# A change to a kernel

A Trainium2 kernel in Tile. Each change is traced through the code before it is run; then its result is given, and at the end why.

## The inputs

From the reference program:

~~~python
D_MODEL = 2048
BATCH = 1
SEQ = 256
DEPTH = 1
DEC_BATCH = 8
DEC_SEQ = 8
PAST_LEN = 2048
PAGE_SIZE = 128
D_MIX = 2 * D_MODEL
GATE_WIDTH = D_MIX // 2
GATE_HEADS = 16
GATE_HEAD_DIM = GATE_WIDTH // GATE_HEADS
CHUNK = 128
SSM_WIDTH = D_MIX - GATE_WIDTH
SSM_HEAD_DIM = 64
SSM_HEADS = SSM_WIDTH // SSM_HEAD_DIM
SSM_GROUPS = 4
SSM_STATE = 128
SSM_CONV = 4
SSM_CHUNK = 128
SSM_CONV_DIM = SSM_WIDTH + 2 * SSM_GROUPS * SSM_STATE
IN_DIM = 2 * GATE_WIDTH + SSM_WIDTH + SSM_CONV_DIM + SSM_HEADS
D_FF = 11 * D_MODEL // 4
FFN_CONV = 3
EPS = 1e-6
kernel_name = "hybrid_chunkmlp_ssd_convffn_step"
_drawn_inputs = setup_inputs
def setup_inputs(seed: int = 0) -> dict:
    key = jax.random.key(seed)
    ks = jax.random.split(key, 32)
    nrm = jax.random.normal
    f32 = jnp.float32
    dt0 = jnp.exp(jax.random.uniform(ks[12], (DEPTH, SSM_HEADS), f32, np.log(1e-3), np.log(1e-1)))
    return {
        "x_prompt": nrm(ks[0], (BATCH, SEQ, D_MODEL), f32),
        "x_sample": nrm(ks[1], (DEC_BATCH, DEC_SEQ, D_MODEL), f32),
        "state_ssm": 0.1 * nrm(ks[2], (DEPTH, DEC_BATCH, SSM_HEADS, SSM_HEAD_DIM, SSM_STATE), f32),
        "state_ssm_conv": nrm(ks[3], (DEPTH, DEC_BATCH, SSM_CONV - 1, SSM_CONV_DIM), f32),
        "state_ffn_conv": nrm(ks[4], (DEPTH, DEC_BATCH, FFN_CONV - 1, 2 * D_FF), f32),
        "norm_mix_pre": 1.0 + 0.1 * nrm(ks[5], (DEPTH, D_MODEL), f32),
        "w_in": nrm(ks[6], (DEPTH, D_MODEL, IN_DIM), f32) * D_MODEL ** -0.5,
        "gate_ln_g": 1.0 + 0.1 * nrm(ks[7], (DEPTH, GATE_WIDTH), f32),
        "gate_ln_b": 0.01 * nrm(ks[8], (DEPTH, GATE_WIDTH), f32),
        "gate_w_s": nrm(ks[9], (DEPTH, GATE_HEADS, CHUNK, CHUNK), f32) * CHUNK ** -0.5,
        "gate_b_s": 1.0 + 0.1 * nrm(ks[10], (DEPTH, GATE_HEADS, CHUNK), f32),
        "ssm_conv_w": nrm(ks[11], (DEPTH, SSM_CONV, SSM_CONV_DIM), f32) * SSM_CONV ** -0.5,
        "ssm_conv_b": 0.01 * nrm(ks[13], (DEPTH, SSM_CONV_DIM), f32),
        "ssm_dt_bias": dt0 + jnp.log(-jnp.expm1(-dt0)),
        "ssm_a_log": jnp.log(jax.random.uniform(ks[14], (DEPTH, SSM_HEADS), f32, 1.0, 16.0)),
        "ssm_d": 1.0 + 0.1 * nrm(ks[15], (DEPTH, SSM_HEADS), f32),
        "ssm_norm_w": 1.0 + 0.1 * nrm(ks[16], (DEPTH, SSM_WIDTH), f32),
        "w_out": nrm(ks[17], (DEPTH, D_MIX, D_MODEL), f32) * D_MIX ** -0.5,
        "norm_mix_post": 1.0 + 0.1 * nrm(ks[18], (DEPTH, D_MODEL), f32),
        "norm_ffn_pre": 1.0 + 0.1 * nrm(ks[19], (DEPTH, D_MODEL), f32),
        "ffn_w_up": nrm(ks[20], (DEPTH, D_MODEL, 2 * D_FF), f32) * D_MODEL ** -0.5,
        "ffn_conv_w": nrm(ks[21], (DEPTH, FFN_CONV, 2 * D_FF), f32) * FFN_CONV ** -0.5,
        "ffn_conv_b": 0.01 * nrm(ks[22], (DEPTH, 2 * D_FF), f32),
        "ffn_w_down": nrm(ks[23], (DEPTH, D_FF, D_MODEL), f32) * D_FF ** -0.5,
        "norm_ffn_post": 1.0 + 0.1 * nrm(ks[24], (DEPTH, D_MODEL), f32),
    }
def setup_inputs(seed=0):
    import zlib
    import numpy as np
    out = dict(_drawn_inputs(seed))
    spreads = {}
    factors = {'gate_ln_b': 5.747, 'ssm_conv_b': 3.861, 'ffn_conv_b': 6.964}
    for name, (base, spread) in spreads.items():
        noise = np.random.default_rng([zlib.crc32(name.encode()), seed]).standard_normal(out[name].shape)
        drawn = base * np.exp(spread * noise) if base else spread * noise
        out[name] = __import__('jax').numpy.asarray(drawn.astype(out[name].dtype))
    for name, factor in factors.items():
        out[name] = (out[name] * factor).astype(out[name].dtype)
    return out
~~~

## The kernel

This version passes the check below. Parts that the changes do not touch are left out, as marked.

~~~python
from contextlib import ExitStack, contextmanager, nullcontext
import concourse.bass as bass
import concourse.tile as tile
from concourse import mybir
from concourse._compat import with_exitstack
from concourse.masks import make_block_diagonal, make_identity, make_lower_triangular, make_upper_triangular
F32 = mybir.dt.float32
F32R = mybir.dt.float32r
I32 = mybir.dt.int32
AF = mybir.ActivationFunctionType
ALU = mybir.AluOpType
PSUM = bass.MemoryType.PSUM
DRAM = bass.MemoryType.DRAM
P = 128
NP = 256
NB, TS = 8, 8
NS = NB * TS
NT = NP + NS
D = 2048
KD = D // P
DFF = 5632
NF = DFF // P
NH = 32
EPS = 1e-6
EARLY = 10
D_COL = 4 * KD + 120 + 8 * NF
# ... lines 27 to 36 left out
):
    nc = tc.nc
    act, dve, pool, pe, sp = nc.scalar, nc.vector, nc.gpsimd, nc.tensor, nc.sync
    w_in, w_out, ffn_w_up, ffn_w_down = w_in[0], w_out[0], ffn_w_up[0], ffn_w_down[0]
    cp = ctx.enter_context(tc.tile_pool(name="cp", bufs=1))
    dr = ctx.enter_context(tc.tile_pool(name="dr", bufs=1, space=DRAM))
    wp = ctx.enter_context(tc.tile_pool(name="wp", bufs=3))
    tp = ctx.enter_context(tc.tile_pool(name="tp", bufs=2))
    mm = ctx.enter_context(tc.tile_pool(name="mm", bufs=4, space=PSUM))
    ms = ctx.enter_context(tc.tile_pool(name="ms", bufs=4, space=PSUM))
    def misc(name):
        return ms.tile([P, 512], F32, tag="ms", name=name)
    ident = cp.tile([P, P], F32, name="ident")
    with tc.high_priority(offset=200000):
        make_identity(nc, ident)
    ones = cp.tile([P, P], F32, name="ones")
    with tc.high_priority(offset=300000):
        dve.memset(ones, 1.0)
        ps = misc("early")
        for _ in range(EARLY):
            pe.matmul(ps[:, :P], ones, ones, start=True, stop=True)
    upper = cp.tile([P, P], F32, name="upper")
    later = cp.tile([P, P], F32, name="later")
    bd2 = cp.tile([P, P], F32, name="bd2")
    bsel = cp.tile([P, 4], F32, name="bsel")
    upper_s = cp.tile([P, NS], F32, name="upper_s")
    cmask = cp.tile([P, NB, 32], F32, name="cmask")
# ... lines 64 to 80 left out
    prm = cp.tile([P, cols.shape[1]], F32, name="prm")
    def col(i):
        return prm[:, i:i + 1]
    def first():
        return tc.high_priority(offset=200000)
    slab_load, split_after, both, rounded = [], [None], [], []
    def slab(src, half=0, begins=False):
        n = src.shape[2]
        with tc.high_priority(offset=100000):
            m = n * src.shape[1]
            if not half:
                both[:] = [wp.tile([P, 1024], F32 if i == 0 else F32R, tag=t, name=t, bufs=3) for i, t in enumerate(("wraw", "whi", "wlo"))]
# ... lines 93 to 101 left out
        def block(k, c, width=P):
            o = k * n + c * width
            return hi[:, o:o + width], lo[:, o:o + width]
        return block
    def by_tokens(ps, x, xs, w, halves, first, last, by_part=False):
        chunks = [(x[i][:, P * c:P * c + P], wi, ps[c][g], g) for c in range(2) for g in halves for i, wi in ((0, 0), (1, 0), (0, 1))]
        both_parts = [(xs, 0, ps[2][g], g) for g in halves]
        high = [(xs[:, :NS], 1, ps[2][g][:NS], g) for g in halves]
        if by_part:
            todo = [p for i in range(2) for p in chunks[i::3]] + both_parts + chunks[2::3] + high
        else:
            todo = chunks + [p for pair in (zip(high, both_parts) if last else zip(both_parts, high)) for p in pair]
        for at, (xi, wi, out, g) in enumerate(todo):
            begins, ends = (out.shape[0] == P and not any(p[2] is out for p in ps_) for ps_ in (todo[:at], todo[at + 1:]))
            made = pe.matmul(out, xi, w[g][wi], start=first and begins, stop=last and ends)
        part_last[:] = [made.ins]
    def banks(name):
        return [[pool_.tile([P, 512], F32, tag=tag, name=name) for _ in range(2)] for pool_, tag in ((mm, "mm"), (mm, "mm"), (ms, "ms"))]
    def accumulate(ps, w, xhi, xlo, first, last):
        whi, wlo = w
        made_so_far[0] += 3
        pe.matmul(ps, whi, xhi, start=first, stop=False)
        pe.matmul(ps, whi, xlo, start=False, stop=False)
        last_made[0] = pe.matmul(ps, wlo, xhi, start=False, stop=last).ins
        return last_made[0]
    def rows_of(w, k0, nk, c0, n):
        return w[k0 * P:(k0 + nk) * P, c0:c0 + n].rearrange("(k p) n -> p k n", p=P)
    hT, part_last = [None, None], []
    bg, side, due, made_so_far, last_made = [], [], {}, [0], [None]
    def advance(tasks, task):
        try:
            need = next(task) or (0, 0)
            due[task] = made_so_far[0] + need[0], need[1]
            return True
        except StopIteration:
            tasks.remove(task)
            return False
    def tick(room=10000):
        def may(task):
            at, least = due.get(task, (0, 0))
            return made_so_far[0] >= at and room >= least
        for task in list(side):
            if may(task):
                advance(side, task)
        while bg and may(bg[0]):
            if advance(bg, bg[0]):
                return
    def finish(task):
        while task in side:
            advance(side, task)
        while task in bg:
            advance(bg, bg[0])
    def project(w, c0, evac, width=512, spare=False, late=None, quiet=0, ready=None, after=None, ahead=1, rate=1, more=None, held=None):
        nb = width // P
        ps = [misc(f"ps_{c0}_{j}") if spare else mm.tile([P, 512], F32, tag="mm", name=f"ps_{c0}_{j}") for j in range(nb)]
# ... lines 157 to 204 left out
    def parts_of(nb):
        return (slice(0, P), slice(P, NT)) if nb == KD - 1 else (slice(0, NT),)
    def chunk_out(w, ck, hi, lo, begins, done=None, rate=1, apart=False):
        for nb in range(KD):
            if nb % 2 == 0:
                wb = slab(rows_of(w, 4 * ck, 4, P * nb, 256))
            ps = mm.tile([P, 512], F32, tag="mm", name=f"pd_{ck}_{nb}")
            for k in range(4):
                made = accumulate(ps[:, :NT], wb(k, nb % 2), hi[:, k, :], lo[:, k, :], k == 0, k == 3)
            with first():
                if begins:
                    act.copy(acc[:, nb, :], ps[:, :NT])
                else:
                    for ts in parts_of(nb) if apart else (slice(0, NT),):
                        added_last[:] = [dve.tensor_tensor(out=acc[:, nb, ts], in0=acc[:, nb, ts], in1=ps[:, ts], op=ALU.add).ins]
            if done is not None:
                done(nb)
            if nb % 2 == 1:
                for _ in range(rate):
                    tick()
        pd_last.append(made)
    def rsqrt_of(ss, scale, n, rows=P, tiles=None):
        v, r, t = tiles or (tp.tile([P, n], F32, tag=f"rs_{i}{n}", name=f"rs_{i}", bufs=b)[:rows] for i, b in (("v", 2), ("r", 3), ("t", 2)))
        dve.tensor_scalar(out=v, in0=ss, scalar1=scale, scalar2=EPS, op0=ALU.mult, op1=ALU.add)
        dve.tensor_scalar(out=r.bitcast(I32), in0=v.bitcast(I32), scalar1=-0.5, scalar2=float(0x5F3759DF),
                          op0=ALU.mult, op1=ALU.add)
        for _ in range(3):
            dve.scalar_tensor_tensor(out=t, in0=v, scalar=-0.5, in1=r, op0=ALU.mult, op1=ALU.mult)
            dve.tensor_tensor(out=t, in0=t, in1=r, op=ALU.mult)
            ins = dve.scalar_tensor_tensor(out=r, in0=t, scalar=1.5, in1=r, op0=ALU.add, op1=ALU.mult).ins
        rsqrt_ins.append(ins)
        return r
    rsqrt_ins, sums_ins, spread_ins, rooted, low, high = [], [], [], [], [], []
    def rsqrt_by_root(rest, ps, scale, rows=P):
        v = tp.tile([P, 3], F32, tag="rs_v3", name="rs_v")[:rows]
        r = tp.tile([P, 3], F32, tag="rs_r3", name="rs_r", bufs=3)[:rows]
        t = tp.tile([P, 3], F32, tag="rs_t3", name="rs_t")[:rows]
        s = tp.tile([P, 3], F32, tag="rs_s3", name="rs_s")[:rows]
# ... lines 243 to 251 left out
    def token_sums(*sqs):
        ps = misc("tsum")
        for c, o in enumerate((0, P, NT - P)):
            for i, sq in enumerate(sqs):
                ins = pe.matmul(ps[:, c:c + 1], sq[:, o:o + P], ones[:, 0:1], start=i == 0, stop=i == len(sqs) - 1).ins
        sums_ins.append(ins)
        return ps[:, 0:3]
    def spread(r, out=None):
        ps = misc("spread")
        for c, o in ((2, NT - P), (0, 0), (1, P)):
            spread_ins.append(pe.transpose(ps[:, o:o + P], r[:, c:c + 1].to_broadcast([P, P]), ident).ins)
        if out is not None:
            act.copy(out, ps[:, :NT])
        return ps[:, :NT]
    SN = NT // 32
    def partial_sums(total, to):
        turned = tp.tile([P, NT], F32, tag="pv", name="turned", bufs=4)
        dve.transpose(out=turned, in_=total)
        small = tp.tile([P, NT], F32, tag="pv", name="small", bufs=4)
        part = small[:, 0:SN]
        dve.tensor_reduce(out=part, in_=turned.rearrange("p (s f) -> p s f", f=32), axis=mybir.AxisListType.X, op=ALU.add)
        sp.dma_start(to, part)
        return small
    def root_by_vector(small, parts, scale, out):
        total, v, r, t = (small[:, SN * i:SN * i + SN] for i in range(1, 5))
        four = small[:, 5 * SN:9 * SN].rearrange("p (i s) -> p i s", i=4)
        for q in range(4):
            sp.dma_start(four[32 * q:32 * q + 32], parts.rearrange("(i t) s -> t i s", i=4))
        dve.tensor_reduce(out=total, in_=four.rearrange("p i s -> p s i"), axis=mybir.AxisListType.X, op=ALU.add)
        rsqrt_of(total, scale, SN, tiles=(v, r, t))
        dve.transpose(out=out.rearrange("p (s f) -> p s f", f=32), in_=r.unsqueeze(2).to_broadcast([P, SN, 32]))
    def add_square(total, x, begins, adder=pool, place=("sq", 2)):
        if begins:
            act.activation(total, x, AF.Square)
        else:
            sq = tp.tile([P, NT], F32, tag=place[0], name="sq", bufs=place[1])
            act.activation(sq, x, AF.Square)
            adder.tensor_tensor(out=total, in0=total, in1=sq, op=ALU.add)
    def squares_of(total):
        one, held = [], []
        def step(nb):
            if nb < KD - 3:
                add_square(total, acc[:, nb, :], nb == 0)
                if nb == 0:
                    act.activation(tp.tile([P, 1], F32, name="root_there", bufs=1), total[:, 0:1], AF.Sqrt)
                return
            with first():
                if nb < KD - 1:
                    held.append(misc("sq_ps")[:, :NT])
                else:
                    one.append(tp.tile([P, NT], F32, tag="sq", name="sq", bufs=2))
# ... lines 303 to 307 left out
    dacs_d = dr.tile([NH, NT + NS], F32, name="dacs_d")
    tot_d = dr.tile([NH, NB], F32, name="tot_d")
    s1_d, x1_d = ([dr.tile([P, 512], F32, name=f"{n}_d{g}") for g in range(3)] for n in ("s1", "x1"))
    b_d = dr.tile([NT, 512], F32, name="b_d")
    ssq_d = [dr.tile([P, NT // 32], F32, name=f"ssq_d{i}") for i in range(4)]
    hp = ctx.enter_context(tc.tile_pool(name="hp", bufs=1))
    hT[0] = hp.tile([P, KD, NT], F32R, tag="h_hi", name="h_hi")
    hT[1] = hp.tile([P, KD, NT], F32R, tag="h_lo", name="h_lo")
    r1 = hp.tile([P, NT], F32, name="r1")
    acc = hp.tile([P, KD, NT], F32, name="acc_mix")
    d_col = prm[:, D_COL:D_COL + 16]
    bias_bc = cp.tile([P, NH], F32, name="bias_bc")
    a_bc = cp.tile([P, NH], F32, name="a_bc")
    prm_at = dict(zip(("norm", "sc", "fw0", "fw1", "fw2", "fb"),
                      ((0, KD, 2 * KD, 3 * KD), (4 * KD, 4 * KD + 96), *((4 * KD + 120 + 2 * NF * i,) for i in range(4)))))
    sst = cp.tile([P, 24, NB, 3], F32, name="sst")
    behind_r1, func_ins = [], []
    def params():
        with tc.issue_after(slab_load[-1]):
            sp.dma_start(prm, cols)
            sp.dma_start(sst, sconv)
    def with_r1_there():
        there = tp.tile([P, 1], F32, name="r1_there")
        behind_r1.append(pool.tensor_copy(there, r1[:, 0:1]).ins)
    def scaled(ps, func, out):
        ev = tp.tile([P, NT], F32, tag="pv", name="ev", bufs=4)
        with first():
            dve.tensor_tensor(out=ev, in0=ps[:, :NT], in1=r1, op=ALU.mult)
        func_ins.append(act.activation(out, ev, func).ins)
    def split(hi, lo, x, scale=None):
        if scale is None:
            act.copy(hi, x)
            made = dve.tensor_tensor(out=lo, in0=x, in1=hi.bitcast(F32), op=ALU.subtract)
        else:
            high.append(act.activation(hi, x, AF.Copy, scale=scale).ins)
            made = dve.scalar_tensor_tensor(out=lo, in0=x, scalar=scale, in1=hi.bitcast(F32), op0=ALU.mult, op1=ALU.subtract)
        return made.ins
    def out_parts(pool_, name):
        return (pool_.tile([P, 4, NT], F32R, tag=f"{name}hi", name=f"{name}hi"),
                pool_.tile([P, 4, NT], F32R, tag=f"{name}lo", name=f"{name}lo"))
    TOK = ((0, P), (P, P), (NP, NS))
    def by_token(ps, x, c):
        pe.transpose(ps, x[:, P * c:P * c + P], ident)
    def to_tokens(x, rows):
        for o in range(0, NT, NS):
            t = tp.tile([P, NT], F32, tag="pv", name="turned", bufs=4)[:, :4 * NS].rearrange("p (r f) -> p r f", r=2)
            dve.transpose(out=t.rearrange("p r (j f) -> p r j f", j=4), in_=x[:, :, o:o + NS].rearrange("p j (r t) -> p r j t", t=32))
            for i in range(4):
                pool.dma_start(rows[o:o + NS, P * i:P * i + P].rearrange("(r t) f -> t r f", t=32), t[32 * i:32 * i + 32])
            yield
    def in_order(ap):
        return ap.rearrange("p (i j f) -> p j i f", j=4, f=32)
    def fourfold(out, x, i):
        act.copy(out.rearrange("p k (q t) -> p k q t", q=4), x[:, :, NP + 32 * i:NP + 32 * i + 32].unsqueeze(2).to_broadcast([P, 4, 4, 32]))
        return out
    with ExitStack() as mctx:
        op = mctx.enter_context(tc.tile_pool(name="op", bufs=1))
        bT = op.tile([P, 4, NT], F32, name="bT")
        cT = op.tile([P, 4, NT], F32, name="cT")
        pts = op.tile([P, 24, 3], F32, name="pts")
        LP = 347
        def conv_proj(c0, k0, out, *room):
            def evac(j, ps):
# ... lines 371 to 373 left out
                else:
                    pad = op.tile([P, LP], F32, tag="pad", name="pad", bufs=3)
# ... lines 376 to 383 left out
                t = op.tile([P, LP], F32, tag="cv", name="cv", bufs=2)
# ... lines 385 to 396 left out
        def heads_in(g, *room):
            xs = op.tile([P, 4, NT], F32, tag="xs", name="xs", bufs=2)
            conv_proj(X0 + 512 * g, 4 * g, lambda j: xs[:, j, :], *room)
            return xs
        dt = op.tile([P, 5, NH], F32, name="dt")
        sums = op.tile([P, 3, NH], F32, name="sums")
        dec = op.tile([P, 5, NH], F32, name="dec")
        ed = op.tile([P, 4, 4], F32, name="ed")
        tote = op.tile([P, NH, NB], F32, name="tote")
        ps_dt = []
        def dt_columns(s):
            with tc.high_priority(offset=100000):
                raw = wp.tile([P, 1024], F32, tag="wraw", name="wraw_dt", bufs=3)
                sp.dma_start(raw.rearrange("p (k n) -> p k n", n=P), rows_of(w_in, 8 * s, 8, DT0 - 96, P))
            dve.tensor_tensor(out=w_dt[:, 8 * s:8 * s + 8], in0=raw.rearrange("p (k n) -> p k n", n=P)[:, :, 96:],
                              in1=pre[:, 8 * s:8 * s + 8].unsqueeze(2).to_broadcast([P, 8, NH]), op=ALU.mult)
        def dt_products():
            ps_dt.append(misc("ps_dt"))
            for kt in range(KD):
                q = slice(32 * (kt % 4), 32 * (kt % 4) + 32)
                pe.matmul(ps_dt[0][q, :NT], w_dt[:, kt], xf[:, kt, :], start=kt < 4, stop=kt >= KD - 4, tile_position=(0, q.start))
        def steps():
            dtf = op.tile([P, NT + NS + 2 * P], F32, tag="dtf", name="dtf", bufs=1)
# ... lines 420 to 431 left out
            e = op.tile([P, 5, NH], F32, name="sp_e")
            q = dec
            z2 = tp.tile([P, NT], F32, tag="pv", name="sp_z2", bufs=4)[:, :5 * NH].rearrange("p (c h) -> p c h", c=5)
# ... lines 435 to 452 left out
            sums_of = op.tile([P, NT + NS + 2 * P], F32, tag="dtf", name="sums_of", bufs=1)
# ... lines 454 to 481 left out
            totc = op.tile([NH, NB], F32, name="totc")
# ... lines 483 to 497 left out
        with tc.tile_pool(name="gp", bufs=1) as gp:
            vt = gp.tile([P, 3, D], F32, name="vt")
# ... lines 500 to 503 left out
            wS = gp.tile([P, 4, NB, TS], F32, name="wS")
            pool.memset(wS[NS:], 0.0)
            held = gp.tile([P, 1], F32, name="held")
            def load_x(k, n):
                cs = slice(KD + NT * k if k else 0, KD + NT * (k + n))
                act.dma_start(flat[:, cs], xT[:, cs])
# ... lines 510 to 515 left out
            def x_ready(k0, nk):
                with tc.high_priority(offset=100000), tc.issue_after(rounded[0]) if rounded else nullcontext():
                    for kt in range(k0, k0 + nk):
                        x = xf[:, kt, :]
                        x_split.append(act.activation(hT[0][:, kt, :], x, AF.Copy, scale=pre[:, kt:kt + 1]).ins)
                        dve.scalar_tensor_tensor(out=hT[1][:, kt, :], in0=x, scalar=pre[:, kt:kt + 1],
                                                 in1=hT[0][:, kt, :].bitcast(F32), op0=ALU.mult, op1=ALU.subtract)
                        if kt % 2 == 0 and kt < 10:
                            with tc.issue_after(x_split[-1]):
                                load_x(kt + 6, 2)
                        for i in range(2):
                            dve.tensor_copy(xs_two[kt // 8][:, kt % 8, NS * i:NS * i + NS], hT[i][:, kt, NP:])
            def x_squares(kt):
                sq = acc[:, kt:kt + 2, :]
                act.activation(sq, xf[:, kt:kt + 2, :], AF.Square)
                if kt:
                    dve.tensor_tensor(out=acc[:, 0:2, :], in0=acc[:, 0:2, :], in1=sq, op=ALU.add)
            def root():
                dve.tensor_tensor(out=acc[:, 0, :], in0=acc[:, 0, :], in1=acc[:, 1, :], op=ALU.add)
                ps = misc("tsum")
                for c in range(2):
                    pe.matmul(ps[:, c:c + 1], acc[:, 0, P * c:P * c + P], ones[:, 0:1], start=True, stop=True)
                for h in range(2):
                    pe.matmul(ps[64 * h:64 * h + 64, 2:3], acc[:, 0, NP:NT], ones[:, 0:1], start=True, stop=True, tile_position=(0, 64 * h))
                return rsqrt_of(ps[:, 0:3], 1.0 / D, 3)
            w_dt = op.tile([P, 4, NT], F32, tag="xs", name="w_dt", bufs=2).rearrange("p j n -> p (j n)")[:, :KD * NH]\
                .rearrange("p (k n) -> p k n", n=NH)
            xs_two = [gp.tile([P, 4, NT], F32R, tag="vf", name="xs_two", bufs=2).rearrange("p j n -> p (j n)")[:, :8 * P]
                      .rearrange("p (k n) -> p k n", n=P) for _ in range(2)]
            for n in range(2):
# ... lines 546 to 585 left out
                with first():
                    for c, g in ((0, 0), (0, 1), (1, 0), (1, 1), (2, 0), (2, 1)):
                        at, src = slice(0, NS if c == 2 else P), ps[c][g]
                        if c == 2:
                            src = acc[:, 2 + 2 * g:4 + 2 * g, :].rearrange("p k n -> p (k n)")[:NS, :512]
# ... lines 591 to 596 left out
            def layer_norm():
                mv = gp.tile([P, 3, 2], F32, name="mv")
                pool.memset(mv, 1.0)
                for c, (o, n) in enumerate(TOK):
                    st = gp.tile([P, 4, 6], F32, tag="bn", name="bn", bufs=2)
                    for q in range(4):
                        dve.bn_stats(st[:n, q, :], vt[:n, c, 512 * q:512 * q + 512])
                    dve.bn_aggr(mv[:n, c, :], st[:n].rearrange("p a b -> p (a b)"))
                    yield
                lr = rsqrt_of(mv[:, :, 1], 1.0, 3)
                rows = []
                def load(q):
                    cs = slice(512 * q, 512 * q + 512)
                    for name, src in (("lg", gate_ln_g), ("lb", gate_ln_b)):
                        rows.append(gp.tile([P, 512], F32, tag=name, name=name, bufs=2))
                        with tc.issue_after(behind_r1[0]):
                            pool.dma_start(rows[-1], src[0:1, cs].broadcast_to([P, 512]))
                load(0)
                load(1)
                yield
                for q in range(4):
                    for c, (o, n) in enumerate(TOK):
                        v = vt[:n, c, 512 * q:512 * q + 512]
                        dve.scalar_tensor_tensor(out=v, in0=v, scalar=mv[:n, c, 0:1], in1=rows[2 * q][:n], op0=ALU.subtract, op1=ALU.mult)
                        dve.scalar_tensor_tensor(out=v, in0=v, scalar=lr[:n, c:c + 1], in1=rows[2 * q + 1][:n], op0=ALU.mult, op1=ALU.add)
                        if c == 2 and q < 2:
                            load(q + 2)
                        yield
                act.dma_start(o_v_p[0, 0].rearrange("t h d -> t (h d)"), vt[:, 1, :])
                act.dma_start(o_v_s[0].rearrange("b t h d -> (b t) (h d)"), vt[:NS, 2, :])
            def gate_up(g):
                uf = gp.tile([P, 4, NT], F32, tag="vf", name="uf", bufs=2)
                project(w_in, U0 + 512 * g, lambda j, ps: scaled(ps, AF.Gelu, uf[:, j, :]))
                return uf
            def gate_mix(g, uf, res):
                wT = gp.tile([P, 4, P], F32, tag="wT", name="wT", bufs=1)
                w8 = gp.tile([NS, 4, TS], F32, tag="w8", name="w8", bufs=1)
                bs = gp.tile([P, 4, P], F32, tag="bs", name="bs", bufs=1)
                with tc.issue_after(behind_r1[0]):
                    pool.dma_start(wT, gate_wT[:, 4 * g:4 * g + 4, :])
                    pool.dma_start(w8, gate_w8[:, 4 * g:4 * g + 4, :])
                    pool.dma_start(bs, gate_b_s[0:1, 4 * g:4 * g + 4, :].broadcast_to([P, 4, P]))
                yield
                with tc.issue_after(rsqrt_ins[1]):
                    dve.tensor_tensor(out=wT, in0=wT, in1=upper.unsqueeze(1).to_broadcast([P, 4, P]), op=ALU.mult)
                    for j in range(4):
                        dve.tensor_tensor(out=wS[:NS, j], in0=w8[:, j].unsqueeze(1).to_broadcast([NS, NB, TS]),
                                          in1=upper_s[:NS].rearrange("p (b t) -> p b t", b=NB), op=ALU.mult)
                yield
                hi, lo = out_parts(hp, "o")
                res += hi, lo
                for j in range(4):
                    fs = slice(512 * g + P * j, 512 * g + P * j + P)
                    ps = misc("sg")
                    for c in range(2):
                        pe.matmul(ps[:, P * c:P * c + P], vt[:, c, fs], wT[:, j, :], start=True, stop=True)
                    pe.matmul(ps[:, NP:NT], vt[:, 2, fs], wS[:, j].rearrange("p b t -> p (b t)"), start=True, stop=True)
                    s = tp.tile([P, NT], F32, tag="ev", name="s", bufs=2)
                    dve.tensor_tensor(out=s[:, :NP].rearrange("p (c t) -> p c t", c=2),
                                      in0=ps[:, :NP].rearrange("p (c t) -> p c t", c=2),
                                      in1=bs[:, j, :].unsqueeze(1).to_broadcast([P, 2, P]), op=ALU.add)
                    dve.tensor_tensor(out=s[:, NP:].rearrange("p (b t) -> p b t", b=NB),
                                      in0=ps[:, NP:NT].rearrange("p (b t) -> p b t", b=NB),
                                      in1=bs[:, j, :TS].unsqueeze(1).to_broadcast([P, NB, TS]), op=ALU.add)
                    dve.tensor_tensor(out=s, in0=s, in1=uf[:, j, :], op=ALU.mult)
                    split(hi[:, j, :], lo[:, j, :], s)
                    if j % 2:
                        yield
            normed = layer_norm()
            bg.append(normed)
            rooms = [gp.tile([P, 4, NT], F32, tag="vf", name="room", bufs=2) for _ in range(2)]
            conv_proj(B0, 16, lambda j: bT[:, j, :], rooms[0])
            conv_proj(C0, 20, lambda j: cT[:, j, :], rooms[1])
            bg.append(tasks)
            b_turned = to_tokens(bT, b_d)
            bg.append(b_turned)
            b_raw = op.tile([P, 4, NT], F32, tag="xs", name="b_raw", bufs=2).rearrange("p j n -> p (j n)")
# ... lines 674 to 676 left out
            finish(b_turned)
            for c in range(2):
                pool.dma_start(b_raw[:, 512 * c:512 * c + 512], b_d[P * c:P * c + P])
            for g in range(4):
                res = []
                mix = gate_mix(g, uf, res)
                bg.append(mix)
                if g < 3:
                    uf = gate_up(g + 1)
                    finish(mix)
                    chunk_out(w_out, g, *res, g == 0)
            finish(mix)
            hi, lo = res
        with tc.tile_pool(name="sd", bufs=1) as sd:
            btok = sd.tile([P, 2, 512], F32, name="btok")
            bsp = sd.tile([P, 2, 512], F32R, name="bsp")
            shared = op.tile([P, NT + NS + 2 * P], F32, tag="dtf", name="cb_cms", bufs=1)
            cb, cms = shared[:, :NT + NS], shared[:, NT + NS:].rearrange("p (b i) -> p b i", b=NB)
            pool.tensor_copy(cb[:NS, :NS], ident[:NS, :NS])
            pool.tensor_copy(cb[NS:, NT:], ident[NS:, NS:])
            for c in range(2):
                act.copy(btok[:, c].rearrange("p (j i f) -> p j i f", j=4, f=32), in_order(b_raw[:, 512 * c:512 * c + 512]))
            b4 = [sd.tile([P, 512], F32, tag=tag, name="b4", bufs=n) for tag, n in (("s1", 1), ("xde", 2))]
            for i in range(2):
                o = NP + 32 * i
                sp.dma_start(b4[i], b_d[o:o + 32].unsqueeze(0).broadcast_to([4, 32, 512]))
            def b_of_samples():
                for i in range(2):
                    act.copy(bsp[:, i].rearrange("p (j i f) -> p j i f", j=4, f=32), in_order(b4[i]))
                    for rs in (slice(32, 64), slice(96, P)):
                        h = bsp[rs, i].rearrange("p (j i f) -> p j i f", j=4, f=32)
                        dve.tensor_tensor(out=h, in0=in_order(b4[i][rs]), in1=h.bitcast(F32), op=ALU.subtract)
            def load_state(g, i):
                st = [sd.tile([P, 512], F32, tag="st", name="st", bufs=6) for _ in range(2)]
                for h in range(2):
                    sp.dma_start(st[h], state_ssm[4 * h + i, g])
                return st
            sts_of = {g: [] for g in range(4)}
            def by_head(ap):
                return ap.rearrange("p (h d) -> p h d", d=64)
            x_of = {0: x0}
            rest, y_made = [], {}
            def ssd(g):
                xs = x_of[g]
                h0 = 8 * g
                bs = slice(P * g, P * g + P)
                def load_sums(j):
                    cs = sd.tile([P, 2, NT], F32, tag="cs", name="cs", bufs=3)
                    o = NS * (j // 2)
                    sp.dma_start(cs, dacs_d[h0 + 2 * j:h0 + 2 * j + 2, o:o + NT].unsqueeze(0).broadcast_to([P, 2, NT]))
                    return cs
                sts = sts_of[g]
                if g == 0:
                    sts += [load_state(0, i) for i in range(3)]
                st3 = [sd.tile([P, 2, NT], F32, tag="cs", name="st3", bufs=3).rearrange("p i n -> p (i n)")[:, :512] for _ in range(2)]
                for h in range(2):
                    sp.dma_start(st3[h], state_ssm[4 * h + 3, g])
                cs_of = {0: load_sums(0)}
                x4 = sd.tile([P, 2, 512], F32, tag="xsp", name="x4", bufs=1)
                for i in range(2):
                    fourfold(x4[:, i].rearrange("p (k n) -> p k n", n=P), xs, i)
                xdt = sd.tile([P, 3, 512], F32, tag="xdt", name="xdt", bufs=1)
                def times(out, ps, c, at=slice(0, P), h=slice(0, 8)):
                    n = h.stop - h.start
                    dve.tensor_tensor(out=by_head(out), in0=by_head(ps),
                                      in1=dt[at, c, h0 + h.start:h0 + h.stop].unsqueeze(2).to_broadcast([at.stop - at.start, n, 64]), op=ALU.mult)
                def decayed(i, c):
                    xde = sd.tile([P, 512], F32, tag="xde", name="xde", bufs=2)
                    pool.tensor_tensor(out=by_head(xde), in0=by_head(xdt[:, c, :]),
                                       in1=dec[:, i, h0:h0 + 8].unsqueeze(2).to_broadcast([P, 8, 64]), op=ALU.mult)
                    return xde
                def x_of_samples(i):
                    ps = misc("xt_ps")
                    for j in range(4):
                        by_token(ps[:, P * j:P * j + P], x4[:, i, P * j:P * j + P], 0)
                    return ps
                def samples_split(i, ps):
                    xq = sd.tile([P, 512], F32, tag="xde", name="xq", bufs=2)
                    times(xq, ps, 3 + i)
                    act.copy(xsp[:, i], xq)
                    dve.tensor_tensor(out=xsp[64:, i], in0=xq[64:], in1=xsp[64:, i].bitcast(F32), op=ALU.subtract)
                def samples_rows(i, ps):
                    for r in range(2):
                        at = slice(64 - 64 * r + 32 * i, 96 - 64 * r + 32 * i)
                        times(xdt[at, 2, 256 * r:256 * r + 256], ps[at, 256 * r:256 * r + 256], 2, at, slice(4 * r, 4 * r + 4))
                for c in range(2):
                    ps = misc("xt_ps")
# ... lines 764 to 775 left out
                dve.tensor_tensor(out=cb[:, NS:NT].rearrange("p (c t) -> p c t", c=2),
                                  in0=ps[:, :NP].rearrange("p (c t) -> p c t", c=2),
                                  in1=upper.unsqueeze(1).to_broadcast([P, 2, P]), op=ALU.mult)
                dve.tensor_tensor(out=cb[NS:, :NS], in0=ps[NS:, NP:NT], in1=upper_s[NS:], op=ALU.mult)
                dve.tensor_tensor(out=cb[:NS, NT:], in0=ps[:NS, NP:NT], in1=upper_s[:NS], op=ALU.mult)
                for hb in range(2):
                    dve.tensor_tensor(out=cms[:, 4 * hb:4 * hb + 4], in0=cmask[:, 4 * hb:4 * hb + 4],
                                      in1=cT[:, g, NP + 32 * hb:NP + 32 * hb + 32].unsqueeze(1).to_broadcast([P, 4, 32]),
                                      op=ALU.mult)
                if g == 0:
                    yield 48, 0
                    with tc.issue_after(last_made[0]):
                        b_of_samples()
                yield 48, 72
                ps_x = [x_of_samples(i) for i in range(2)]
                ps_s = misc("s1_ps")
                pe.matmul(ps_s, btok[:, 0, bs], x0d, start=True, stop=True)
                ps_yo = misc("yo_ps")
                def with_c(i, st):
                    for r in range(2):
                        for h in range(2):
                            row = 64 * r + 32 * h
                            pe.matmul(ps_yo[row:row + 32, :256], cms[:, 4 * h + i, :], st[h][:, 256 * r:256 * r + 256],
                                      start=i == 0, stop=i == 3, tile_position=(0, row))
                def picked(i):
                    bm = sd.tile([P, 2, P], F32R, tag="bm", name="bm", bufs=2)
                    act.activation(bm, bsp[:, :, bs].bitcast(F32), AF.Copy, scale=bsel[:, i:i + 1])
                    return bm
                def shrunk(i, st):
                    with first():
                        for h in range(2):
                            pool.tensor_tensor(out=by_head(st[h]), in0=by_head(st[h]),
                                               in1=tote[:, h0:h0 + 8, 4 * h + i:4 * h + i + 1].to_broadcast([P, 8, 64]), op=ALU.mult)
                def grown(st, bm):
                    for h in range(2):
                        ps = misc("up_ps")
                        made = pe.matmul(ps, bm[:, h], xsp[:, h], start=True, stop=True)
                        with first():
                            dve.tensor_tensor(out=st[h], in0=st[h], in1=ps, op=ALU.add)
                    return made.ins
                def store_state(i, st, by=act):
                    for h in range(2):
                        by.dma_start(o_ssm_s[4 * h + i, g], st[h])
                def yo_to_xdt():
                    for r in range(2):
                        at = slice(64 * r, 64 * r + 64)
                        dve.tensor_tensor(out=by_head(xdt[at, 2, 256 * r:256 * r + 256]), in0=by_head(ps_yo[at, :256]),
                                          in1=ed[at, g, :].unsqueeze(2).to_broadcast([64, 4, 64]), op=ALU.mult)
                bms = {}
                def end(i, by=act):
                    made = grown(sts[i], bms.pop(i))
                    store_state(i, sts[i], by)
                    return made
                for i in range(4):
                    with_c(i, sts[i] if i < 3 else st3)
                xsp = sd.tile([P, 2, 512], F32R, tag="xsp", name="xsp", bufs=1)
                s1 = sd.tile([P, 512], F32, tag="s1", name="s1", bufs=1)
                samples_split(0, ps_x[0])
                act.copy(s1, ps_s)
                yield 24, 0
                made = {}
                def places(hl):
                    return ((NS, P), (NS + P, P), (0, NS)) if hl < 4 else ((0, P), (P, P), (NP, NS))
                def decays(hl):
                    j, i = hl // 2, hl % 2
                    at = places(hl)
                    if i == 0:
                        cs = cs_of[j]
                        cpx = sd.tile([P, 2, P], F32, tag="cpx", name="cpx", bufs=2)
                        act.activation(cpx, cs[:, :, at[1][0]:at[1][0] + P], AF.Exp)
                        pool.tensor_tensor(out=cpx, in0=cpx, in1=cT[:, g, P:2 * P].unsqueeze(1).to_broadcast([P, 2, P]),
                                           op=ALU.mult)
                    else:
                        cs, cpx = made[hl - 1][1:]
                    m = cs[:, i]
                    for c, (o, n) in enumerate(at):
                        act.activation(m[:, o:o + n], m[:, o:o + n], AF.Relu, scale=-1.0, bias=sums[:, c, h0 + hl:h0 + hl + 1])
                    act.activation(m, m, AF.Exp, scale=-1.0)
                    o = NS * (hl // 4)
                    dve.tensor_tensor(out=m, in0=m, in1=cb[:, o:o + NT], op=ALU.mult)
                    made[hl] = m, cs, cpx
                def products(j):
                    ps = misc("y_ps")
                    pair = [(i, *made[2 * j + i]) for i in range(2)]
                    def both(cols, w, x, **flags):
                        for i, m, _, cpx in pair:
                            hl = 2 * j + i
                            pe.matmul(ps[64 * i:64 * i + 64, cols], w(hl), x(hl, m, cpx), tile_position=(0, 64 * i), **flags)
                    def hs(hl):
                        return slice(64 * hl, 64 * hl + 64)
                    c0, c1, sm = (slice(o, o + n) for o, n in places(2 * j))
                    both(slice(0, P), lambda hl: xdt[:, 0, hs(hl)], lambda hl, m, cpx: m[:, c0], start=True, stop=True)
                    both(slice(P, NP), lambda hl: xdt[:, 1, hs(hl)], lambda hl, m, cpx: m[:, c1], start=True, stop=False)
                    both(slice(P, NP), lambda hl: s1[:, hs(hl)], lambda hl, m, cpx: cpx[:, hl % 2, :], start=False, stop=True)
                    both(slice(NP, NT), lambda hl: xdt[:, 2, hs(hl)], lambda hl, m, cpx: m[:, sm], start=True, stop=True)
                    y_made[g] = j
                    y = xs[:, j, :]
# ... lines 873 to 881 left out
                for n in range(13 - e):
                    if n == 0:
                        samples_split(1, ps_x[1])
                    if n == 1:
                        for i in range(2):
                            samples_rows(i, ps_x[i])
                        yo_to_xdt()
                    if n in ends and not (n == 10 and g == 3):
                        end(ends[n])
                    for i in picks.get(n, ()):
# ... lines 892 to 895 left out
                    with tc.issue_after(last_made[0]):
                        for j in decays_of.get(n, ()):
                            cs_of[j] = load_sums(j)
                        if n in states and states[n][0] < 4:
                            sts_of[states[n][0]].append(load_state(*states[n]))
                    if n in shrinks:
                        shrunk(shrinks[n], sts[shrinks[n]])
                    if n in heads:
                        with tc.issue_after(last_made[0]):
                            decays(heads[n])
                    if n < 12 - e:
                        yield 24, 48 if n + 1 in (0, 1, 2, 5, 7, 10) and (g < 3 or n < 7) else 0
                x1d = decayed(1, 1)
                pool.tensor_tensor(out=by_head(s1), in0=by_head(s1),
                                   in1=dec[:, 2, h0:h0 + 8].unsqueeze(2).to_broadcast([P, 8, 64]), op=ALU.mult)
                if g == 3:
                    at_end[g] = s1, x1d
                    rest.append(lambda: end(3, pool))
                else:
                    yield 24, 24
                    sp.dma_start(s1_d[g], s1)
                    sp.dma_start(x1_d[g], x1d)
            at_end = {}
            def load_ends():
                s1s = sd.tile([P, 3, 512], F32, tag="xdt", name="s1s", bufs=1)
                for g in range(3):
                    x1 = sd.tile([P, 2, NT], F32, tag="cs", name="x1s", bufs=3).rearrange("p i n -> p (i n)")[:, :512]
                    sp.dma_start(x1, x1_d[g])
                    sp.dma_start(s1s[:, g], s1_d[g])
                    at_end[g] = s1s[:, g], x1
            def final(g):
                ps = misc("fin_ps")
                s1, x1d = at_end[g]
                yield pe.matmul(ps, btok[:, 1, P * g:P * g + P], x1d, start=True, stop=True).ins
                act.copy(x1d, ps)
                yield
                dve.tensor_tensor(out=s1, in0=s1, in1=x1d, op=ALU.add)
                pool.dma_start(o_ssm_p[g], s1)
                yield
            tasks = [ssd(g) for g in range(4)]
            res = [[] for _ in range(4)]
            def heads_out(g):
                ssq = hp.tile([P, NT], F32, tag="ssq", name="ssq")
                y = x_of.pop(g)
                def z_evac(j, ps):
                    while y_made.get(g, -1) < j:
                        advance(bg, bg[0])
                    zs = tp.tile([P, NT], F32, tag="ev", name="zs", bufs=2)
                    with first():
                        scaled(ps, AF.Silu, zs)
                        dve.tensor_tensor(out=y[:, j, :], in0=y[:, j, :], in1=zs, op=ALU.mult)
                        add_square(ssq, y[:, j, :], j == 0, dve)
                project(w_in, Z0 + 512 * g, z_evac)
                def norm():
                    yield 24, 0
                    small = partial_sums(ssq, ssq_d[g])
                    yield 24, 0
                    rb = tp.tile([P, NT], F32, tag="pv", name="rb", bufs=4)
                    root_by_vector(small, ssq_d[g], 1.0 / 512, rb)
                    res[g] += [h[:, KD - 4:] for h in hT] if g == 3 else out_parts(hp, "o")
                    for j in range(4):
                        dve.tensor_tensor(out=y[:, j, :], in0=y[:, j, :], in1=rb, op=ALU.mult)
                        split(res[g][0][:, j, :], res[g][1][:, j, :], y[:, j, :], col(prm_at["norm"][3] + 4 * g + j))
                task = norm()
                side.append(task)
                return task
            def heads_in_next(g):
                x_of[g] = heads_in(g)
                bg.append(tasks[g])
# ... lines 965 to 981 left out
            sq2 = hp.tile([P, NT], F32, tag="ssq", name="sq2")
# ... lines 983 to 1009 left out
            sq3 = hp.tile([P, NT], F32, tag="ssq", name="sq3")
            xr, added = {}, []
            def load_x(q):
                xr[q] = op.tile([P, 4, NT], F32, tag="xs", name="xr", bufs=2)
                sp.dma_start(xr[q], xT[:, KD + 4 * q * NT:KD + (4 * q + 4) * NT].rearrange("p (k n) -> p k n", n=NT))
            def x1_ready(k0, nk):
                for kt in range(k0, k0 + nk):
                    q, k = kt // 4, kt % 4
                    a = acc[:, kt, :]
                    with first() if kt < 2 else tc.high_priority(offset=100000):
# ... lines 1020 to 1023 left out
                        if kt < 3:
                            with tc.issue_after(high[-1]):
                                next(ends[kt])
                        if k == 3 and q < 2:
                            load_x(q + 2)
            load_x(0)
# ... lines 1030 to 1035 left out
            room = [op.tile([P, 4, NT], F32, tag="xs", name="sq_two", bufs=2) for _ in range(2)]
# ... lines 1037 to 1045 left out
    with tc.tile_pool(name="fp", bufs=1) as fp:
        r3 = fp.tile([P, NT], F32, name="r3")
        LF = 338
        ptf = fp.tile([P, 2 * NF, 2], F32, name="ptf")
        def ffn_up(g):
            fst = fp.tile([P, 2, 4, NB, 2], F32, tag="fst", name="fst", bufs=2)
# ... lines 1052 to 1054 left out
            stg = fp.tile([P, 2, 4, NB, 2], F32, tag="stg", name="stg", bufs=2)
            gcv = fp.tile([P, 4, LF], F32, tag="gcv", name="gcv", bufs=2)
            hi = fp.tile([P, 4, NT], F32R, tag="fhi", name="fhi", bufs=2)
            lo = fp.tile([P, 4, NT], F32R, tag="flo", name="flo", bufs=2)
            def evac(half, j, ps):
                k = NF * half + 4 * g + j
                n = 336
                pad = fp.tile([P, LF], F32, tag="pad", name="pad", bufs=5)
# ... lines 1063 to 1071 left out
                else:
                    t = fp.tile([P, LF], F32, tag="ucv", name="ucv", bufs=2)
# ... lines 1074 to 1083 left out
                a = fp.tile([P, NT], F32, tag="a", name="a", bufs=2)
# ... lines 1085 to 1089 left out
            if g == 0:
# ... lines 1091 to 1104 left out
                ps = mm.tile([P, 512], F32, tag="mm", name="ps_other")
# ... lines 1106 to 1118 left out
        sq4 = fp.tile([P, NT], F32, name="sq4")
        ident_r = fp.tile([P, P], F32R, name="ident_r")
        act.copy(ident_r, ident)
        squares, one = squares_of(sq4)
        def last(nb):
            a = acc[:, nb, :]
            squares(nb)
            act.activation(a, a, AF.Copy, scale=col(prm_at["norm"][2] + nb))
        IN_PARTS = (0, 1, 2, 4, 5, 7, 8, 9, 11, 12, 13, 14)
        def x1_parts(nb):
            if nb in IN_PARTS:
                split(hT[0][:, (nb - 4) % KD, :], hT[1][:, (nb - 4) % KD, :], x1[:, nb, :])
        NG = NF // 4
        nxt = ffn_up(0)
        for g in range(NG):
# ... lines 1134 to 1136 left out
            if g == 0:
                acc = fp.tile([P, KD, NT], F32, name="acc_ffn")
            chunk_out(ffn_w_down, g, hi, lo, g == 0, last if g == NG - 1 else x1_parts if g == NG - 2 else None, apart=g == NG - 1)
        act.dma_start(o_fconv_p, ptf)
        BY_PE, BY_VECTOR, BY_POOL = (1, 5, 7, 9, 11, 12, 14), (0, 2, 4, 8, 13), (3, 6, 10, 15)
        x1p, taken = {}, {}
        @contextmanager
        def behind(eng):
            with tc.issue_after(taken[eng]) if eng in taken else nullcontext():
                yield
        def hand_over(pool_, tag, *blocks):
            for nb in blocks:
                with behind("pe"):
                    x1p[nb] = pool_.tile([P, 512], F32, tag=tag, name="x1p")[:, :NT]
                    if nb in IN_PARTS:
                        pe.matmul(x1p[nb], ident_r, hT[0][:, (nb - 4) % KD, :], start=True, stop=False)
                        made = pe.matmul(x1p[nb], ident_r, hT[1][:, (nb - 4) % KD, :], start=False, stop=nb in BY_VECTOR)
                    else:
                        made = pe.matmul(x1p[nb], ident, x1[:, nb, :], start=True, stop=nb in BY_VECTOR)
                    taken["pe"] = made.ins
        def add_in(nb):
            with behind("pe"):
                taken["pe"] = pe.matmul(x1p[nb], ident, acc[:, nb, :], start=False, stop=True).ins
            with behind("act"):
                taken["act"] = act.copy(acc[:, nb, :], x1p[nb]).ins
        def by_vector(*ops):
            for op, nb in ops:
                f = acc[:, nb, :]
                with behind("dve"):
                    taken["dve"] = dve.tensor_tensor(out=f, in0=f, in1=r4 if op == ALU.mult else x1p[nb], op=op).ins
# ... lines 1167 to 1175 left out
        with behind("pe"):
            r4 = spread(r)
            r4s = fp.tile([P, NT], F32, name="r4s")
# ... lines 1179 to 1210 left out
_OUTS = [
# ... lines 1212 to 1219 left out
    def blocks(v):
        return v.reshape(-1, P).T
    def states(v, n):
        return v.reshape(v.shape[0], v.shape[1], n, P).transpose(3, 2, 0, 1)
# ... lines 1224 to 1242 left out
def returned(r):
    import numpy as np
    y = r["out_y"].transpose(2, 1, 0).reshape(NT, D)
    def rows(v):
        return np.moveaxis(v, (1, 0), (-2, -1)).reshape(*v.shape[2:], -1)
    def heads(v):
        return v.transpose(0, 1, 3, 2).reshape(1, -1, NH, 64, P)
    out = (y[:NP][None], y[NP:].reshape(NB, TS, D), heads(r["out_ssm_state_prompt"][None]),
           rows(r["out_ssm_conv_prompt"])[None, None], rows(r["out_ffn_conv_prompt"])[None, None],
           r["out_chunk_v_prompt"], heads(r["out_ssm_state_sample"]),
           rows(r["out_ssm_conv_sample"])[None], rows(r["out_ffn_conv_sample"])[None], r["out_chunk_v_sample"])
    return tuple(np.ascontiguousarray(v) for v in out)
def kernel(**inputs):
# ... lines 1256 to 1262 left out
    args = [nc.dram_tensor(name, a.shape, _mybir.dt.from_np(a.dtype), kind="ExternalInput").ap() for name, a in arrays.items()]
    for name, shape in _OUTS:
        args.append(nc.dram_tensor(f"out_{name}", shape, _mybir.dt.float32, kind="ExternalOutput").ap())
# ... lines 1266 to 1270 left out
~~~

## The check

Each version is built for the chip and then run in the instruction-level simulator with its race detector on. The run must end, and the outputs must be finite and agree with the reference within bounds. A version can fail by a data race, a semaphore race, a deadlock, NaN or inf, wrong values, a read of memory that it has not written, or a refusal by the build. The simulator fills memory that was never written with NaN and refuses most reads of bytes that still belong to an earlier tile. Tile gives a tile its slot at its first write; tiles of one tag take their slots in the order in which the code first writes them, while other ready work may be reordered; a deadlock over slots is found when the kernel is built.

## Change 1, to the kernel above

~~~diff
--- before.py
+++ after.py
@@ -683,6 +683,12 @@
                 bg.append(mix)
                 if g < 3:
                     uf = gate_up(g + 1)
+                    if g == 2:
+                        b4 = [[tp.tile([P, NT], F32, tag="pv", name="b4", bufs=4)[:, :256] for _ in range(2)] for _ in range(2)]
+                        for i in range(2):
+                            o = NP + 32 * i
+                            for h in range(2):
+                                pool.dma_start(b4[i][h], b_d[o:o + 32, 256 * h:256 * h + 256].unsqueeze(0).broadcast_to([4, 32, 256]))
                     finish(mix)
                     chunk_out(w_out, g, *res, g == 0)
             finish(mix)
@@ -696,16 +702,14 @@
             pool.tensor_copy(cb[NS:, NT:], ident[NS:, NS:])
             for c in range(2):
                 act.copy(btok[:, c].rearrange("p (j i f) -> p j i f", j=4, f=32), in_order(b_raw[:, 512 * c:512 * c + 512]))
-            b4 = [sd.tile([P, 512], F32, tag=tag, name="b4", bufs=n) for tag, n in (("s1", 1), ("xde", 2))]
-            for i in range(2):
-                o = NP + 32 * i
-                sp.dma_start(b4[i], b_d[o:o + 32].unsqueeze(0).broadcast_to([4, 32, 512]))
             def b_of_samples():
                 for i in range(2):
-                    act.copy(bsp[:, i].rearrange("p (j i f) -> p j i f", j=4, f=32), in_order(b4[i]))
-                    for rs in (slice(32, 64), slice(96, P)):
-                        h = bsp[rs, i].rearrange("p (j i f) -> p j i f", j=4, f=32)
-                        dve.tensor_tensor(out=h, in0=in_order(b4[i][rs]), in1=h.bitcast(F32), op=ALU.subtract)
+                    for h in range(2):
+                        out = bsp[:, i].rearrange("p (j i f) -> p j i f", j=4, f=32)[:, :, 2 * h:2 * h + 2]
+                        raw = in_order(b4[i][h])
+                        act.copy(out, raw)
+                        for rs in (slice(32, 64), slice(96, P)):
+                            dve.tensor_tensor(out=out[rs], in0=raw[rs], in1=out[rs].bitcast(F32), op=ALU.subtract)
             def load_state(g, i):
                 st = [sd.tile([P, 512], F32, tag="st", name="st", bufs=6) for _ in range(2)]
                 for h in range(2):
@@ -904,7 +908,7 @@
                         with tc.issue_after(last_made[0]):
                             decays(heads[n])
                     if n < 12 - e:
-                        yield 24, 48 if n + 1 in (0, 1, 2, 5, 7, 10) and (g < 3 or n < 7) else 0
+                        yield 24, 96 if n == 2 else 48 if n + 1 in (0, 1, 2, 5, 7, 10) and (g < 3 or n < 7) else 0
                 x1d = decayed(1, 1)
                 pool.tensor_tensor(out=by_head(s1), in0=by_head(s1),
                                    in1=dec[:, 2, h0:h0 + 8].unsqueeze(2).to_broadcast([P, 8, 64]), op=ALU.mult)
@@ -956,6 +960,8 @@
                     for j in range(4):
                         dve.tensor_tensor(out=y[:, j, :], in0=y[:, j, :], in1=rb, op=ALU.mult)
                         split(res[g][0][:, j, :], res[g][1][:, j, :], y[:, j, :], col(prm_at["norm"][3] + 4 * g + j))
+                        if j == 1:
+                            yield 24, 0
                 task = norm()
                 side.append(task)
                 return task
~~~

### Trace

1. The diff, in order.
 - Gate loop, `g == 2`, after `gate_up(3)`: four tiles `[P, NT]` of `tp` tag "pv" (bufs=4), cut to 256 columns and filled by `pool.dma_start` from rows 256–319 of `b_d`.
 - `sd` block: the two `[P, 512]` `b4` tiles (tags "s1", "xde") and their two `sp` DMAs go.
 - `b_of_samples`: four half copies into `bsp`, with eight subtractions.
 - `ssd`: the yield at `n == 2` asks for room 96 where it asked for 0.
 - `norm`: a new `yield 24, 0` after `j == 1`.

2. Shapes of the DMAs. `b_d` is `[NT, 512]`. For i=0, o=256; for i=1, o=288, and the last row is 319. Columns are 0:256 or 256:512. The source `[4, 32, 256]` has 128 rows of 256 elements, and the target is `[128, 256]` in rows of pitch 320. Element counts agree, the dtype is F32 on both sides, and a source may repeat. The partitions are walked in dim 0 only. Pool may issue a plain DMA into SBUF. No access leaves its tile.

3. Does `b_d` hold its data by then? `to_tokens(bT, b_d)` writes rows o to o+63 for o = 0, 64, ..., 256, so the last trip covers 256–319. `finish(b_turned)` runs all five trips before the `g` loop begins. The same-queue position alone proves nothing: the Trainium skill's DMA page says two DMAs on one queue are not ordered, and a completion semaphore is needed. `b_d` is a tile of the `dr` pool, so the write-to-read dependency is tracked and a wait is generated. `b_raw` reads rows 0–255 only. This closes.

4. Index map. `in_order` on 256 columns with j=4, f=32 gives i=2, hence `[p, 4, 2, 32]`. Column 256h + 128i' + 32j + f of `b_d` is index i = 2h + i' of the old full map. The output view takes `[:, :, 2 * h:2 * h + 2]`, that is i = 2h and 2h+1, also `[p, 4, 2, 32]`. For h=0 this covers i=0,1; for h=1, i=2,3. Both values of h with both values of i fill all 2 × 512 columns of `bsp`.

5. The low part. `act.copy(out, raw)` writes all 128 partitions rounded to F32R. Then partitions 32–63 and 96–127 become `raw - out`. Input, second input and output start on the same quadrant, 32 or 96, so the two SBUF inputs do not begin in different quadrants. `bitcast(F32)` keeps a 4-byte element, so a strided view keeps its steps. Each subtraction touches the half just copied; the other half's copy touches other columns. The values equal the old ones.

6. Does "pv" with four slots deadlock? `b4` fills all four, and its readers are in `b_of_samples`, inside `ssd(0)`. Any "pv" tile first written in the code between them would wait on a reader written later.
 - `gate_up(3)` makes four `ev` tiles by `scaled`, but its call precedes the `b4` lines; each is read by the Gelu activation written directly after it, so slots come free. With `held` and `late` at their defaults, nothing printed defers these evacuations, though the body of `project` is partly left out.
 - `gate_mix(2)` and `gate_mix(3)` use tag "ev" of `tp`, plus "wT", "w8", "bs" and PSUM, not "pv".
 - `layer_norm`, the earlier `tasks` entry and `b_turned` stand ahead in `bg`; `finish(b_turned)` exhausts them, so `sp_z2` and `turned` are past.
 - `chunk_out` makes no "pv" tile.

7. Next printed "pv" users: `scaled` from `z_evac`, and then `norm`. In `z_evac(0)` the loop `while y_made.get(g, -1) < j: advance(bg, bg[0])` runs before `scaled`. `y_made[0]` is set in `products`, which follows `b_of_samples` in the generator. So the readers of `b4` are written before the fifth "pv" tile, whatever the ticks do. `conv_proj` for a next group may stand between; its printed tiles are "pad" and "cv" from `op`, with the rest left out and not guessed.

8. Can the four Pool DMAs block something they need? They wait on the Gelu reads of `gate_up(3)`, which need PSUM, `r1` and a `uf` slot of tag "vf". That slot's older user is `uf(1)`, read by `gate_mix(1)`, finished in the previous trip. `gate_mix(2)`'s own Pool DMAs may stand before or after; if they stand after, its products wait on the Gelus, and nothing in `gate_up(3)` waits on them. No cycle is visible. The later `act` reads in `b_of_samples` stand under `issue_after(last_made[0])`, a matmul already written; it is on another engine, so it gives them no edge.

9. Removed tiles. "s1" and "xde" lose their first holder. In `ssd(0)` the first "xde" is now an ordinary writer and `s1` takes an empty slot. `s1` is still written by `act.copy(s1, ps_s)` before `products` reads it. `bsp` still comes from `b_of_samples`, before `picked`. The two `sp` DMAs carried no wait that another instruction relied on. "pv" tiles keep `[P, NT]`, so space does not grow.

10. The yield. The conditional binds inside the tuple: `(24, 96 if n == 2 else ...)`. For n=0 the room is 48, for n=2 it is 96, for n=3 it is 0. `may` only delays; `chunk_out` ticks with 10000, and `z_evac` and `finish` call `advance` without the test. Could the generator stall for good? The forced paths close that; program order inside one generator is unchanged.

11. The `norm` yield. `rb` and `y` stay live across it. `side` is polled at every `tick`, so the rest runs at the first tick 24 matmuls later. Could four newer "pv" tiles, or the next "xs" tile that reuses `y`, be written in between? A 512-wide projection has 16 × 4 × 3 = 192 matmuls, and the three waits of `norm` sum to 72. Whether its first evacuation can come earlier lies in the left-out lines of `project`; the room value 96 suits a count of the 192, which favours evacuation near the end. The consumers of `res[g]` are in left-out lines, but `norm` already had two yields before `res[g]` was filled, so some completion of the task was already needed. `finish(task)` would run any number of yields.

12. Forecast: no printed line yields a fault. The riskiest new access is `b4` holding every "pv" slot until `b_of_samples`; the `while y_made.get(g, -1) < j` loop before `scaled` closes it for the printed users. What remains is a slot deadlock through unseen lines around the longer lives of `b4`, `rb` and `y`. A pass is expected.

Verdict before the run: it passes the check (chance of passing: 80 in 100).

### Result

The version passed the check.

## Why change 1 passed

A near version deadlocked:

~~~text
DeadlockException: Deadlock detected!
Tile pad_4599 (needed by I-4600, InstMemset from kernel.py::378) is waiting for a slot of tag 'pad' (without tag= or offset=, a tile's tag is its name) of pool 'op' (bufs=3); all of that tag's slots are held by pad_4515, pad_4541, pad_4573.
Tile bs_3609 (needed by I-3612, InstDMACopy from kernel.py::638) is waiting for a slot of tag 'bs' (without tag= or offset=, a tile's tag is its name) of pool 'gp' (bufs=1); all of that tag's slots are held by bs_3027.
Tile ev_2664 (needed by I-2665, InstTensorTensor from kernel.py::335) is waiting for a slot of tag 'pv' of pool 'tp' (bufs=4); all of that tag's slots are held by b4_2400, b4_2401, b4_2402, b4_2403.
[cut]
~~~

From that version to this one:

~~~diff
--- before.py
+++ after.py
@@ -678,9 +678,4 @@
             for c in range(2):
                 pool.dma_start(b_raw[:, 512 * c:512 * c + 512], b_d[P * c:P * c + P])
-            b4 = [[tp.tile([P, NT], F32, tag="pv", name="b4", bufs=4)[:, :256] for _ in range(2)] for _ in range(2)]
-            for i in range(2):
-                o = NP + 32 * i
-                for h in range(2):
-                    pool.dma_start(b4[i][h], b_d[o:o + 32, 256 * h:256 * h + 256].unsqueeze(0).broadcast_to([4, 32, 256]))
             for g in range(4):
                 res = []
@@ -689,4 +684,10 @@
                 if g < 3:
                     uf = gate_up(g + 1)
+                    if g == 2:
+                        b4 = [[tp.tile([P, NT], F32, tag="pv", name="b4", bufs=4)[:, :256] for _ in range(2)] for _ in range(2)]
+                        for i in range(2):
+                            o = NP + 32 * i
+                            for h in range(2):
+                                pool.dma_start(b4[i][h], b_d[o:o + 32, 256 * h:256 * h + 256].unsqueeze(0).broadcast_to([4, 32, 256]))
                     finish(mix)
                     chunk_out(w_out, g, *res, g == 0)
~~~

The easiest break was slot starvation of tag "pv" (bufs=4). The four `b4` tiles take every slot, and their only readers are in `b_of_samples`, inside `ssd(0)`. Any "pv" tile first written between the two waits for those readers. The rule comes from the check's text and the message: a tag's tiles are first written in code order, and a slot frees only after its tile's last use.

In the near version the `b4` lines stood before `for g in range(4):`. The loop's `gate_up(g + 1)` then reached `ev = tp.tile([P, NT], F32, tag="pv", name="ev", bufs=4)` in `scaled`. The message says so: ev_2664, needed by I-2665, an InstTensorTensor, waits while b4_2400 to b4_2403 hold all four slots. That is likely the first evacuation of `gate_up(1)`. The waits of bs_3609 and pad_4599 are likely downstream; the message is cut.

The line that keeps this version right is `if g == 2:`, placed after `uf = gate_up(g + 1)`. `gate_up(3)` is the last, so its `ev` tiles come before `b4`. The next printed user, `scaled` from `z_evac(0)`, follows `while y_made.get(g, -1) < j`, which forces `ssd(0)` past `b_of_samples` first.

On a chip. No chip run of this version is shown, and a pass in the simulator leaves that open.

The trace in hindsight. The forecast was right. Steps 6 and 7 decided it: step 6 puts `gate_up(3)` ahead of the `b4` lines and finds no printed "pv" tile after them in the gate loop; step 7 closes `z_evac(0)` by the `y_made` loop. 

The recount agrees: 16 × 4 × 3 = 192 matmuls, 3 × 24 = 72, five trips of `to_tokens`.

Steps 6, 7 and 11 leaned on left-out lines of `project`, `conv_proj` and the consumers of `res[g]`; "the room value 96 suits a count of the 192" in step 11 is a guess. The pass settles for the checker that the longer lives of `b4`, `rb` and `y` cause no slot deadlock, and that neither new wait stalls.

To carry over. When a change parks long-lived tiles in all slots of a shared tag, list every first write of that tag between the parking lines and the last reader, in the order in which the code writes them, helper calls such as `scaled` and forced generator steps included.
